# A change to a kernel

A Trainium2 kernel in raw Bass. Each change is traced through the code before it is run; then its result is given, and at the end why.

## The inputs

From the reference program:

~~~python
D_MODEL = 1024
BATCH = 1
SEQ = 256
DEPTH = 2
N_A_LAYERS = DEPTH // 2
N_B_LAYERS = DEPTH - N_A_LAYERS
QB = 128
DA_HEAD_DIM = 64
DA_HEADS = D_MODEL // (2 * DA_HEAD_DIM)
DA_QK = DA_HEADS * 2 * DA_HEAD_DIM
DA_V = DA_HEADS * 2 * DA_HEAD_DIM
DA_IN = 2 * DA_QK + DA_V + DA_V
LAMBDA_INIT = tuple(0.8 - 0.6 * math.exp(-0.3 * l) for l in range(N_A_LAYERS))
SB_HEAD_DIM = 64
SB_HEADS = D_MODEL // SB_HEAD_DIM
SB_W = SB_HEADS * SB_HEAD_DIM
SB_IN = SB_W + SB_W
ROPE_THETA = 500000.0
ROT_DIM = DA_HEAD_DIM // 4
RMS_EPS = 1e-6
N_AB_LAYERS = (DEPTH + 1) // 2
N_C_LAYERS = DEPTH // 2
M_HEADS = 4
M_QK_DIM = 64
M_V_DIM = 128
M_CHUNK = 64
GATE_SOFTCAP = 15.0
G_HEADS = 4
G_K_DIM = 128
G_V_DIM = 128
G_CHUNK = 64
SHORT_CONV = 4
C_HEADS = 8
C_K_DIM = D_MODEL // C_HEADS
C_V_DIM = D_MODEL // C_HEADS
C_CHUNK = 32
D_FF = 2816
FFN_CONV = 3
EPS = 1e-6
M_QK = M_HEADS * M_QK_DIM
M_V = M_HEADS * M_V_DIM
G_QK = G_HEADS * G_K_DIM
G_V = G_HEADS * G_V_DIM
def setup_inputs(seed=0):
    out = dict(first_inputs(seed))
    for name, value in second_inputs(seed + 1).items():
        if name != "x":
            out[name + "_2"] = value
    return out
def setup_inputs(seed=0):
    import zlib
    import numpy as np
    out = dict(_drawn_inputs(seed))
    spreads = {}
    factors = {'a_q_norm': 3.567,
     'a_k_norm': 3.083,
     'a_lk2': 8.0,
     'a_subln': 2.781,
     'kv_norm': 4.094,
     'b_norm': 3.904,
     'norm_gains_2': 3.275,
     'ab_m_norm_2': 8.0,
     'ab_g_a_log_2': 8.0,
     'ab_g_dt_bias_2': 3.098,
     'ab_g_norm_2': 8.0,
     'c_lb_logits_2': 8.0,
     'c_norm_2': 8.0,
     'ffn_conv_b_2': 8.0}
    for name, (base, spread) in spreads.items():
        noise = np.random.default_rng([zlib.crc32(name.encode()), seed]).standard_normal(out[name].shape)
        drawn = base * np.exp(spread * noise) if base else spread * noise
        out[name] = __import__('jax').numpy.asarray(drawn.astype(out[name].dtype))
    for name, factor in factors.items():
        out[name] = (out[name] * factor).astype(out[name].dtype)
    return out
~~~

## The kernel

This version passes the check below. Parts that the changes do not touch are left out, as marked.

~~~python
import itertools
import math
import numpy as np
import concourse.bass as bass
from concourse import mybir
F32 = mybir.dt.float32
F32R = mybir.dt.float32r
I32 = mybir.dt.int32
ALU = mybir.AluOpType
ACT = mybir.ActivationFunctionType
AX = mybir.AxisListType
P = 128
D = 1024
S = 256
ST = S // P
KT = D // P
NC = 512
EPS = 1e-6
DA_HEADS, DA_DIM = 8, 64
SB_HEADS, SB_DIM = 16, 64
M_HEADS, G_HEADS, C_HEADS = 4, 4, 8
D_FF = 2816
FT = D_FF // P
# ... lines 24 to 27 left out
PK = 2
PIECE = PK * NC
RAW, SPLIT, AHEAD = 6, 3, 2
SCR = 13312
AB_MQK, AB_MV, AB_MO, AB_MG, AB_GQKV, AB_GG, AB_GAB = 0, 512, 1024, 1536, 1544, 3080, 3592
ROW = {}
def _rows():
    at = 0
    for name, n in [("a_norm", 8), ("kv_norm", 8), ("b_norm", 8), ("subln", 1), ("n00", 8), ("n02", 8),
                    ("n10", 8), ("n12", 8), ("m_norm", 4), ("g_norm", 4), ("c_norm", 8), ("lb", 16),
                    ("conv_m", 16)]:
        ROW[name] = at
        at += n
    assert at <= P
    ROW["conv_g"] = P
    for l in range(2):
# ... lines 44 to 50 stand in the diff
    for name, n in [("ident", P), ("causal_neg", P), ("cos", ST * ROT // 2), ("sin", ST * ROT // 2), ("upper", P),
                    ("after", P), ("sb_neg", P), ("neg_ones", P), ("ones", P), ("sb_mask", 3 * P), ("sb_bias", 3 * P),
                    ("levels", P * len(LEVELS)), ("select", 4 * P)]:
        CONST[name] = (at, n)
        at += n
    return at
N_CONST = _const()
FIRST_CONST = CONST["upper"][0]
def constant_table():
    t = np.zeros((P, N_CONST), np.float32)
    r, c = np.arange(P)[:, None], np.arange(P)[None, :]
    def put(name, value):
        at, n = CONST[name]
        t[:, at:at + n] = value
    put("ident", r == c)
    put("upper", r <= c)
    put("after", r > c)
    put("sb_neg", -(r >= c).astype(np.float32))
    put("neg_ones", -1.0)
    put("ones", 1.0)
    put("causal_neg", np.where(c <= r, 0.0, NEG))
    strict = (r < c).astype(np.float32)
    full = np.ones((P, P), np.float32)
    put("sb_mask", np.concatenate([strict, full, strict], 1))
    put("sb_bias", np.where(np.concatenate([strict, full, strict], 1) > 0, 0.0, NEG))
    put("levels", np.concatenate([(r // (2 * n) == c // (2 * n)) & (r // n % 2 == 0) & (c // n % 2 == 1)
                                  for n in LEVELS], 1))
    half = ROT // 2
    inv = np.power(np.float32(ROPE_THETA), -np.arange(half, dtype=np.float32) / np.float32(half))
    ang = np.arange(S, dtype=np.float32)[:, None] * inv.astype(np.float32)[None, :]
    for name, f in (("cos", np.cos), ("sin", np.sin)):
        put(name, f(ang).astype(np.float32).reshape(ST, P, half).transpose(1, 0, 2).reshape(P, -1))
    sel = np.zeros((P, 4, P), np.float32)
    for h in range(4):
# ... lines 85 to 90 stand in the diff
    def __call__(self, *args, **kwargs):
        return self
class Engine:
    def __init__(self, nc, queue, name):
        self.queue, self.done, self.value = queue, nc.alloc_semaphore(f"{name}_done"), {}
# ... lines 96 to 98 left out
    def mark(self, *step):
        self.count += 1
        if step:
            self.value[step] = self.count
        return 1
    def also(self, *step):
        self.value[step] = self.count
    def wait_ge(self, other, *step):
        value = other.value.get(step, 1)
# ... lines 108 to 114 stand in the diff
    pool = Engine(nc, nc.gpsimd, "pool")
    sp = Engine(nc, nc.sync, "sp")
    def sb(name, *shape, dt=F32):
        return nc.alloc_sbuf_tensor(name, [P, *shape], dt)
    raw = [sb(f"raw{i}", PIECE) for i in range(RAW)]
    w_hi = [sb(f"w_hi{i}", PIECE, dt=F32R) for i in range(SPLIT)]
    w_lo = [sb(f"w_lo{i}", PIECE, dt=F32R) for i in range(SPLIT)]
# ... lines 122 to 127 left out
    scr = sb("scr", SCR)
    def over_scr(name, at, *shape):
        return nc.alloc_sbuf_tensor_at(name, [P, *shape], F32R, offset=scr_at + 4 * at)
    def over_big(name, at, *shape):
        return nc.alloc_sbuf_tensor_at(name, [P, *shape], F32R, offset=big_at + 4 * at)
    u_t = (sb("u_hi", KT, S, dt=F32R), over_scr("u_lo", SCR - 2048, KT, S))
    u2_t = (sb("u2_hi", KT, S, dt=F32R), over_scr("u2_lo", SCR - 4096, KT, S))
    y_t = (u2_t[0], u_t[1])
    hid = [(over_scr(f"hid_hi{i}", 2048 + i * 2 * S, S), over_scr(f"hid_lo{i}", 2048 + (2 * i + 1) * S, S))
           for i in range(2)]
# ... lines 138 to 145 stand in the diff
    def c_(name, lo=0, hi=None):
        at, n = CONST[name]
        return const[:, at + lo:at + (n if hi is None else hi)]
    def col(name, j=0):
        k = ROW[name]
        return cols[:, k + j:k + j + 1]
    def view(buf, at, *dims):
        n = 1
        for d in dims:
            n *= d
        v = buf[:, at:at + n]
        if len(dims) == 1:
            return v
        names = "abcd"[:len(dims)]
        return v.rearrange(f"p ({' '.join(names)}) -> p {' '.join(names)}",
                           **{m: d for m, d in zip(names[1:], dims[1:])})
    small_at = [0]
    def tiny(*dims):
        n = int(np.prod(dims))
        v = view(small, small_at[0], *dims)
        small_at[0] += n
        assert small_at[0] <= 1024
        return v
# ... lines 169 to 175 left out
    in_const, in_rows, in_gain, in_first = (nc.alloc_semaphore(n) for n in ("in_const", "in_rows", "in_gain",
                                                                           "in_first"))
    in_x = [nc.alloc_semaphore(f"in_x{t}") for t in range(ST)]
# ... lines 179 to 234 stand in the diff
                            ALU.subtract).then_inc(dve.done, dve.mark("lo", i))
    def pe_take():
        i = pe.turn
        pe.turn += 1
        pe.wait_ge(dve, "lo", i)
# ... lines 240 to 248 left out
    def tr(o, src, n=P):
        return pe.q.transpose(o, src, ident[0:n, 0:n])
    def pe_quarter(name, c, i, kind, src_t, u, pair, free=()):
        banks = [2 * pair, 2 * pair + 1]
        n, s = pe_take()
        hi, lo = (view(w[s], 0, PK, NC) for w in (w_hi, w_lo))
        pe.wait_ge(dve, u, "lo", i)
# ... lines 256 to 275 left out
    def pe_chunk(name, c, kind, src_t, u, pair, free=()):
        for i in range(4):
            pe_quarter(name, c, i, kind, src_t, u, pair, free)
    def act_token_half(name, c, dst, pair, norm=None):
# ... lines 280 to 284 left out
        act.q.activation(dst[:, 0], psum[:, 2 * pair, :], ACT.Copy, scale=scale).then_inc(
            act.done, act.mark("ev", name, c))
    def dve_token_half(name, c, dst, pair, norm=None):
        dve.wait_ge(pe, "half1", name, c)
        if norm:
            dve.wait_ge(act, "rstd", norm, 1)
            dve.q.tensor_scalar(dst[:, 1], psum[:, 2 * pair + 1, :], norm_rstd[norm][1], None, ALU.mult).then_inc(
                dve.done, dve.mark("ev", name, c))
        else:
            dve.q.tensor_copy(dst[:, 1], psum[:, 2 * pair + 1, :]).then_inc(dve.done, dve.mark("ev", name, c))
    def act_feature_half(name, c, dst, pair, scale=1.0):
# ... lines 296 to 298 left out
    def dve_feature_half(name, c, dst, pair, scale=1.0):
# ... lines 300 to 302 left out
    def evicted(name, c):
        return [(act, "ev", name, c), (dve, "ev", name, c)]
    eps1, eps4, eps64 = tiny(1), tiny(1), tiny(1)
    def act_rstd(sums, n, dst, *step, eps=eps1):
        act.wait_ge(pool, "eps")
        act.q.activation(dst, sums, ACT.Ln, scale=1.0 / n, bias=eps).then_inc(act.done, act.mark("ln", *step))
        act.wait_ge(act, "ln", *step)
        act.q.activation(dst, dst, ACT.Exp, scale=-0.5).then_inc(act.done, act.mark("rstd", *step))
    norm_sums = {n: [tiny(1) for _ in range(ST)] for n in ("na", "nb", "n00", "n02", "n10", "n12")}
    norm_rstd = {n: [tiny(1) for _ in range(ST)] for n in norm_sums}
    def act_norm(name, dsts, x_ready):
        sums, rstd = norm_sums[name], norm_rstd[name]
        act.q.preload_act_table_set("natural_log_exp_and_others")
        for t in range(ST):
            if x_ready is None:
                act.q.wait_ge(in_x[t], 16)
# ... lines 319 to 375 left out
    def pe_feature(name, src, kk, ready, bank=None):
# ... lines 377 to 387 left out
        for (hi, lo), gain in dsts:
# ... lines 389 to 392 left out
    def dve_feature(name, kk, dsts, bank=None):
        b = 4 + kk if bank is None else bank
        dve.wait_ge(act, "hi", name, kk)
        for (hi, lo), gain in dsts:
# ... lines 397 to 403 left out
        last.then_inc(dve.done, dve.mark(name, "lo", kk))
# ... lines 405 to 425 left out
    def dve_head_norm(name, dst, o, gates, heads, sq, ready):
# ... lines 427 to 429 left out
        for t in range(ST):
            dve.q.tensor_tensor(dst[:, t], o[:, t], gates[:, t], ALU.mult).then_inc(dve.done, dve.mark("gated", name, t))
# ... lines 432 to 439 left out
    def dve_add(name, c):
        for t in range(ST):
            dst = x_res[:, t, c * NC:(c + 1) * NC]
            dve.wait_ge(pe, f"half{t}", name, c)
            dve.q.tensor_tensor(dst, psum[:, 2 * c + t, :], dst, ALU.add).then_inc(
# ... lines 445 to 452 left out
    def act_add_normed(name, src, ready):
# ... lines 454 to 456 left out
        for t in range(ST):
            if t == 1:
                act.wait_ge(dve, "times_gain", name, 1)
            act.q.activation(normed[:, t, :], src[:, t, :], ACT.Square, accum_out=post_sums[name][:, t:t + 1]).then_inc(
# ... lines 461 to 463 left out
    def dve_add_normed(name, src, ready, gains, times_gain):
# ... lines 465 to 467 left out
        for t in (1, 0):
            if t == 0:
                dve.wait_ge(act, "square", name, 0)
            dve.q.tensor_tensor(times_gain[:, t, :], src[:, t, :], post_gain, ALU.mult).then_inc(
                dve.done, dve.mark("times_gain", name, t))
        dve.wait_ge(act, "rstd", name)
        for t in range(ST):
# ... lines 475 to 525 stand in the diff
            pe_feature("na", x_res, kk, [])
# ... lines 527 to 535 stand in the diff
        act_feature("na", 2, NA)
        act_feature("na", 3, NA)
        act_hi()
        for t in range(ST):
# ... lines 540 to 547 stand in the diff
        dve_feature("na", 2, NA)
# ... lines 549 to 584 stand in the diff
        sp.q.wait_ge(out_written, 16)
    A_COLS = (0, 2, 1, 3, 4, 5, 6, 7)
    proj = view(big, 0, ST, 4 * D)
    qk_sq = [view(scr, 6 * P + i * 1024, ST, NC) for i in range(2)]
    probs = [view(scr, 2816 + i * 768, 2, 384) for i in range(2)]
    mixed = [view(scr, 4352 + i * 384, 384) for i in range(2)]
    mixed_t = [view(scr, 5120 + i * 384, 384) for i in range(2)]
# ... lines 592 to 608 left out
    def a_chunk(c):
        return proj[:, :, A_COLS[c] * NC:(A_COLS[c] + 1) * NC]
    def a_groups(c):
        return a_chunk(c).rearrange("p t (g d) -> p t g d", d=DA_DIM)
    def a_feat(c):
        at = 4 * A_COLS[c]
# ... lines 615 to 621 stand in the diff
        c = 3 + n // 4
        pe_quarter("A", c, n % 4, "tokens", u_t, "na", 0, a_evicted(c - 1))
# ... lines 624 to 635 left out
    def dve_a_quarter(n):
        dve_lo()
        if n % 4 == 3 and n < 12:
            dve_token_half("A", 3 + n // 4, a_chunk(3 + n // 4), 0, "na")
# ... lines 640 to 648 stand in the diff
            pe.wait_ge(act, "A.mixT", 1)
        for t in range(ST):
            for j in range(4):
                last = tr(psum[:, b + t, j * P:(j + 1) * P], a_chunk(c)[:, t, j * P:(j + 1) * P])
        last.then_inc(pe.done, pe.mark("A.turned", c))
    def act_a_square(c):
        for step in evicted("A", c):
# ... lines 656 to 665 left out
    def act_a_turned(c):
        act.wait_ge(pe, "A.turned", c)
        act.q.activation(a_feat(c)[:, :, 0:P], b4(A_TURN_BANK[c]), ACT.Copy, scale=qk_col[:, c % 2:c % 2 + 1]).then_inc(
# ... lines 669 to 677 left out
    def dve_a_rope(c):
        x = a_groups(c)
        if c % 2:
            dve.wait_ge(act, "rstd", "A.qk", c)
            dve.q.tensor_tensor(x, x, qk_rstd[:, c].unsqueeze(3).broadcast_to([P, ST, 8, DA_DIM]), ALU.mult).then_inc(
# ... lines 683 to 732 left out
    def act_a_mixed(h):
        act.wait_ge(pe, "A.mix_turned", h)
        if h >= 2:
            act.wait_ge(pe, "A.value", h - 2)
# ... lines 737 to 775 left out
    def dve_a_out(h):
        dve.wait_ge(pe, "A.value", h)
        dve.q.tensor_tensor(ao_tok[:, :, h * P:(h + 1) * P], bo[:, 0:S].rearrange("p (t n) -> p t n", t=ST),
                            inv[:, h, :, 0].unsqueeze(2).broadcast_to([P, ST, P]), ALU.mult).then_inc(
# ... lines 780 to 801 left out
    def dve_a_pair_norm(e):
# ... lines 803 to 805 left out
        dve.q.tensor_tensor(y, y, ao_rstd[:, e].unsqueeze(3).broadcast_to([P, ST, 2, P]), ALU.mult).then_inc(
# ... lines 807 to 810 left out
    def pe_a_out(n):
        c, i = A_OUT[n]
        free = a_evicted(7) if c == 0 else [(act, "A.mixT", DA_HEADS - 1), (dve, "A.out", DA_HEADS - 1)]
        pe_quarter("Ao", c, i, "tokens", u2_t, "ya", c, free)
# ... lines 815 to 826 stand in the diff
                pe_a_turn(0)
        pe_a_turn(1)
# ... lines 829 to 861 left out
    def act_a():
        for _ in range(4):
# ... lines 864 to 869 left out
        act.q.wait_ge(in_first, 32)
# ... lines 871 to 884 left out
        act.wait_ge(dve, "A.qk_col")
# ... lines 886 to 928 left out
        for _ in range(3):
# ... lines 930 to 933 left out
    def dve_a_lambda():
        dve.wait_ge(act, "A.lam_e")
        dve.q.tensor_tensor(neg_lam, lam_e[:, 1:2], lam_e[:, 0:1], ALU.subtract).then_inc(
            dve.done, dve.mark("A.neg_lam"))
# ... lines 938 to 944 stand in the diff
        last.then_inc(dve.done, dve.mark("A.qk_col"))
        for i, (name, half) in enumerate((("cos", 0), ("sin", 1), ("sin", 0), ("cos", 1))):
            last = dve.q.tensor_tensor(
                turns[:, :, i], c_(name).rearrange("p (t d) -> p t d", t=ST).unsqueeze(1).broadcast_to([P, 2, ST, 8]),
                qk_gain[:, :, 8 * half:8 * half + 8].unsqueeze(2).broadcast_to([P, 2, ST, 8]), ALU.mult)
        last.then_inc(dve.done, dve.mark("A.turns"))
        dve.q.tensor_tensor(lam_p, lam_in[:, 0:4:2, :], lam_in[:, 1:4:2, :], ALU.mult).then_inc(
# ... lines 952 to 954 left out
    def dve_a():
        for _ in range(4):
            dve_lo()
        dve_token_half("A", 0, a_chunk(0), 0, "na")
# ... lines 959 to 961 left out
        dve_lo()
        dve_a_rope(0)
# ... lines 964 to 981 stand in the diff
        dve_lo()
        dve_token_half("A", 2, a_chunk(2), 0, "na")
# ... lines 984 to 1078 left out
    lbm, lbe, lbs, lb, q_scale = tiny(8), tiny(2, 8), tiny(8), tiny(8), tiny(8)
    lg = cols[:, ROW["lb"]:ROW["lb"] + 16].rearrange("p (l k) -> p l k", l=2)
    def act_lower_bounds():
# ... lines 1082 to 1088 stand in the diff
            dve.done, dve.mark("C.lb0"))
        dve.wait_ge(act, "C.lb")
        dve.q.tensor_tensor(lbs, lbe[:, 0, :], lbe[:, 1, :], ALU.add).then_inc(dve.done, dve.mark("C.lb1"))
# ... lines 1092 to 1094 left out
        dve.q.tensor_tensor(lbe, lbe, lbs.unsqueeze(1).broadcast_to([P, 2, 8]), ALU.mult).then_inc(
            dve.done, dve.mark("C.lb3"))
        dve.wait_ge(dve, "C.lb3")
        dve.q.tensor_tensor(lb, lbe[:, 0, :], lbe[:, 1, :], ALU.add).then_inc(dve.done, dve.mark("C.lb4"))
        dve.wait_ge(dve, "C.lb4")
        dve.q.tensor_tensor(lb, lb, lbe[:, 0, :], ALU.subtract).then_inc(dve.done, dve.mark("C.lb5"))
        dve.wait_ge(dve, "C.lb5")
        dve.q.tensor_scalar(lb, lb, 0.0, None, ALU.max).then_inc(dve.done, dve.mark("C.lb6"))
        dve.wait_ge(dve, "C.lb6")
        dve.q.tensor_scalar(q_scale, lb, -1.0, 1.0, ALU.mult, ALU.add).then_inc(dve.done, dve.mark("C.lb7"))
        dve.wait_ge(dve, "C.lb7")
        dve.q.tensor_scalar(q_scale, q_scale, P ** -0.5, None, ALU.mult).then_inc(dve.done, dve.mark("C.lb"))
    def pe_b():
        pe.q.wait_ge(in_const, 16)
# ... lines 1109 to 1117 left out
        for step in range(HP + 3):
            hp = step - 3
            if 0 <= hp < HP:
# ... lines 1121 to 1132 left out
                last.then_inc(pe.done, pe.mark("B.value", hp))
            hp = step - 2
            if 0 <= hp < HP:
# ... lines 1136 to 1140 left out
                last.then_inc(pe.done, pe.mark("B.sum", hp))
# ... lines 1142 to 1161 left out
    def act_b():
        for c in range(4):
            for i in range(4):
                act_hi()
                if c == 0:
                    act.wait_ge(pe, "half1", "Ao", 1)
                    act.wait_ge(dve, "nb", "lo", i)
# ... lines 1169 to 1194 left out
        for _ in range(8):
# ... lines 1196 to 1198 left out
    def dve_b():
        dve.q.wait_ge(in_const, 16)
# ... lines 1201 to 1212 left out
        for step in range(HP + 3):
            hp = step - 3
            if 0 <= hp < HP:
                dve.wait_ge(pe, "B.value", hp)
# ... lines 1217 to 1219 left out
            if 0 <= hp < HP:
                dve.wait_ge(pe, "B.sum", hp)
                if hp >= 2:
                    dve.wait_ge(pe, "B.value", hp - 2)
# ... lines 1224 to 1226 left out
            if 0 <= hp < HP:
                i = hp % 2
                dve.wait_ge(act, "B.ln", hp)
                if hp >= 2:
                    dve.wait_ge(pe, "B.sum", hp - 2)
# ... lines 1232 to 1245 left out
        for _ in range(6):
# ... lines 1247 to 1301 left out
    def over_heads(v):
        return v.unsqueeze(2).broadcast_to([P, 4, P])
    def ab_evicted(c):
        return [(dve, "ev", "AB", c)] if c < 4 else [(act, "ev", "AB", c)] if c > 4 else evicted("AB", c)
    AB_FREE = {0: [(dve, "Bo", "x0", 0), (dve, "Bo", "x0", 1)], 1: [(dve, "Bo", "x", 0), (dve, "Bo", "x", 1)]}
    def pe_ab_quarter(c, i):
# ... lines 1308 to 1314 stand in the diff
        dve.wait_ge(act, "AB.gate_w")
        dve.q.tensor_tensor(gate_lo[:, :, :], gate_w[:, :, :], gate_hi[:, :, :].bitcast(F32), ALU.subtract).then_inc(
            dve.done, dve.mark("AB.gate_w"))
    def pe_gate_rows():
        pe.wait_ge(dve, "AB.gate_w")
        for k in range(KT):
            if k % 2 == 0:
                pe.wait_ge(dve, "n00", "lo", k // 2)
# ... lines 1323 to 1328 left out
    def pe_gate_tokens():
        pe.wait_ge(dve, "AB.g_row")
        for t in range(ST):
            last = tr(psum[:, 5, t * 16:(t + 1) * 16], g_row[0:16, t * P:(t + 1) * P], 16)
# ... lines 1333 to 1340 stand in the diff
                                              gate_bias, ALU.mult, ALU.add)
        last.then_inc(dve.done, dve.mark("AB.g_tok"))
    def act_gates():
# ... lines 1344 to 1347 left out
        act.wait_ge(act, "AB.tanh")
        act.q.activation(f_soft, th[:, :, 4:8], ACT.Exp, scale=-15.0).then_inc(act.done, act.mark("AB.f_exp"))
        act.q.activation(a_pos, g_tok[:, :, 8:12], ACT.Abs).then_inc(act.done, act.mark("AB.a_abs"))
# ... lines 1351 to 1357 stand in the diff
    def dve_gates():
        dve.wait_ge(act, "AB.b_exp")
        dve.q.tensor_scalar(beta, beta, 1.0, None, ALU.add).then_inc(dve.done, dve.mark("AB.b_one"))
# ... lines 1361 to 1427 left out
    def act_tap3(c):
        tiles, taps, stride, base = CONV[c]
        act.wait_ge(dve, "ev", "AB", c)
        for f in range(4):
            act.q.activation(cv[:, tiles + f, :], raw_cv[c % 2][:, f, :], ACT.Copy,
                             scale=col(taps, 3 * stride + base + f)).then_inc(act.done, act.mark("tap3", c, f))
    def dve_taps_of(c, fs):
        tiles, taps, stride, base = CONV[c]
        for tap in (2, 1, 0):
            back = 3 - tap
            for f in fs:
                if tap == 2:
                    dve.wait_ge(act, "tap3", c, f)
                else:
                    dve.wait_ge(dve, "tap", c, tap + 1, f)
                dst = cv[:, tiles + f, :]
                dve.q.scalar_tensor_tensor(dst[:, back:], raw_cv[c % 2][:, f, 0:S - back],
                                           col(taps, tap * stride + base + f), dst[:, back:], ALU.mult,
                                           ALU.add).then_inc(dve.done, dve.mark("tap", c, tap, f))
# ... lines 1447 to 1458 left out
    def pool_v_add(n):
# ... lines 1460 to 1463 left out
        dst = gv[:, :, n + 1:]
        pool.q.tensor_tensor(dst, dst, taps_out[n % 2][:, :, 0:S - n - 1], ALU.add).then_inc(
# ... lines 1466 to 1563 left out
    def pe_k_t():
        pe.wait_ge(dve, "AB.at", 1)
# ... lines 1566 to 1629 left out
    def pool_cm(i):
        if i == 0:
            for q in range(2):
                pool.wait_ge(dve, "AB.at", q)
# ... lines 1634 to 1638 left out
        pool.q.tensor_tensor(cm[i % 2], at_, level_mask(i).unsqueeze(1).broadcast_to([P, 8, P]), ALU.mult).then_inc(
# ... lines 1640 to 1709 left out
    def dve_m_gated():
# ... lines 1711 to 1713 left out
        dve.q.scalar_tensor_tensor(by_head(ym[:, :, 0:NC]), by_head(o_gate), 1.0, hm, ALU.add, ALU.mult).then_inc(
# ... lines 1715 to 1721 left out
    def dve_m_heads():
# ... lines 1723 to 1725 left out
        dve.q.tensor_tensor(y, y, head_rstd["M"].unsqueeze(3).broadcast_to([P, ST, 4, P]), ALU.mult).then_inc(
# ... lines 1727 to 1730 left out
    def dve_g_gated(t):
        dve.wait_ge(act, "ev", "AB", 6)
        dve.wait_ge(*((dve, "AB.o", 1) if t else (act, "AB.o", 0)))
        dve.q.tensor_tensor(by_head(ym[:, :, NC:])[:, t], o_raw[:, t], by_head(g_gate)[:, t], ALU.mult).then_inc(
            dve.done, dve.mark("gated", "G", t))
    def dve_g_sums(t):
        sums = head_sums["G"][:, t, :]
        dve.wait_ge(act, "square", "G", t)
        dve.q.tensor_reduce(sums, g_sq[:, t], AX.X, ALU.add).then_inc(dve.done, dve.mark("sum", "G", t))
        dve.wait_ge(dve, "sum", "G", t)
# ... lines 1741 to 1846 left out
    def pe_ab():
        def quarter(n):
            pe_ab_quarter(n // 4, n % 4)
# ... lines 1850 to 1928 left out
    def act_ab():
        def table(name):
# ... lines 1931 to 2028 left out
        for _ in range(3):
# ... lines 2030 to 2123 left out
        for _ in range(3):
            dve_lo()
        dve_mix_end(0, "ab")
    def pool_ab():
# ... lines 2128 to 2130 left out
        pool.q.wait_ge(in_const, 16)
# ... lines 2132 to 2147 left out
        pool.q.tensor_tensor(attn, attn, c_("upper").unsqueeze(1).broadcast_to([P, 8, P]), ALU.mult).then_inc(
# ... lines 2149 to 2180 left out
    def pe_up(l, j):
        for part in range(2):
            n, s = pe_take()
            hi, lo = (view(w[s], 0, 2, KT // 2, P) for w in (w_hi, w_lo))
            pe.wait_ge(dve, f"n{l}2", "lo", 2 * part + 1)
# ... lines 2186 to 2197 left out
    def act_up(l, j):
        act_hi()
        act_hi()
        act.wait_ge(pe, "up", l, j)
# ... lines 2202 to 2207 left out
    def dve_up(l, j):
# ... lines 2209 to 2211 left out
        for tap in (1, 0):
            back = 2 - tap
            for i in range(2):
                if tap == 0:
                    dve.wait_ge(dve, "tap1", l, j, i)
                dve.q.scalar_tensor_tensor(conv[j % 2][:, i, back:], psum[:, j % 2, i * S:(i + 1) * S - back],
                                           col(f"tap{tap}_{l}", j + i * FT), conv[j % 2][:, i, back:], ALU.mult,
                                           ALU.add).then_inc(dve.done, dve.mark(f"tap{tap}", l, j, i))
# ... lines 2220 to 2275 left out
    for n in LEVELS[1:]:
        at = 2048 if n == 2 else at + 4096 // n
# ... lines 2278 to 2282 left out
    GB = 1024
# ... lines 2284 to 2302 left out
    def act_silu_halves(c):
        for b in range(2):
            act.wait_ge(pe, f"half{b}", "C", c)
            dst = c_dst(c)[:, 2 * b:2 * b + 2, :] if c < 4 else c_dst(c)[:, b]
            src = psum[:, 2 * (c % 2 if c < 4 else 0) + b, :]
# ... lines 2308 to 2313 left out
        before = ("C.kept", i - 3, g) if m >= 6 else ("C.diag", (m - 2) // 2) if m >= 2 else ("n10", "lo", 3)
# ... lines 2315 to 2331 left out
    def pe_c_level(i, g):
        n = LEVELS[i]
        b, before = c_bank(i, g)
# ... lines 2335 to 2340 left out
        for j in range(8):
            at = GB * g + P * j
# ... lines 2343 to 2345 left out
    def pe_c_across(g):
        b, before = c_bank(len(LEVELS), g)
# ... lines 2348 to 2350 left out
        for j in range(4):
            at = GB * g + S * j
            last = mm(psum[:, b, P * j:P * j + P], kd_f[:, at:at + P], qd[:, at + P:at + S])
        last.then_inc(pe.done, pe.mark("C.level", len(LEVELS), g))
    def dve_c_right(i, g):
# ... lines 2356 to 2360 left out
        dst = c_pair(qd, n, g, 1)
        dve.q.tensor_tensor(dst, dst, c_whole(n, g, 0), ALU.mult).then_inc(dve.done, dve.mark("C.right", i, g))
    def pool_c_left(i, g):
# ... lines 2364 to 2369 left out
        dst = c_pair(kd_f, n, g, 0)
        pool.q.tensor_tensor(dst, dst, c_whole(n, g, 1), ALU.mult).then_inc(pool.done, pool.mark("C.left", i, g))
    def dve_c_kept(i, g):
# ... lines 2373 to 2378 left out
        dst = group_att(g).rearrange("p j (b two n) -> p (j b) two n", two=2, n=n)[:, :, 1, :].rearrange(
            "p (j b) n -> p j b n", j=8)
        mask = level_mask(i).rearrange("p (b two n) -> p b two n", two=2, n=n)[:, :, 1, :]
        src = psum[:, c_bank(i, g)[0], :].rearrange("p (j b n) -> p j b n", j=8, n=n)
        dve.q.copy_predicated(dst, mask.bitcast(I32).unsqueeze(1).broadcast_to([P, 8, P // (2 * n), n]), src).then_inc(
            dve.done, dve.mark("C.kept", i, g))
    def act_c_kept(i, g):
# ... lines 2386 to 2388 left out
        src = psum[:, c_bank(i, g)[0], :].rearrange("p (j b n) -> p j b n", j=8, n=n)
# ... lines 2390 to 2444 left out
        for _ in range(4):
# ... lines 2446 to 2455 left out
        for _ in range(4):
# ... lines 2457 to 2504 left out
        for _ in range(4):
# ... lines 2506 to 2516 left out
        for _ in range(3):
# ... lines 2518 to 2584 left out
        sp_program()
    all_programs()
# ... lines 2587 to 2610 stand in the diff
~~~

## The check

Each version is built for the chip and then run in the instruction-level simulator with its race detector on. The run must end, and the outputs must be finite and agree with the reference within bounds. A version can fail by a data race, a semaphore race, a deadlock, NaN or inf, wrong values, a read of memory that it has not written, or a refusal by the build. The simulator fills memory that was never written with NaN and refuses most reads of bytes that still belong to an earlier tile.

## Change 1, to the kernel above

~~~diff
--- before.py
+++ after.py
@@ -44,7 +44,6 @@
         for i, name in enumerate(("tap0", "tap1", "tap2", "bias")):
             ROW[f"{name}_{l}"] = (2 + 2 * l + i // 2) * P + (i % 2) * 2 * FT
 _rows()
-ROW_COUNTS = [105, 48, 88, 88, 88, 88]
 CONST = {}
 def _const():
     at = 0
@@ -85,6 +84,94 @@
         sel[h, h] = 1.0
     put("select", sel.reshape(P, -1))
     return t
+PAR = {}
+def _par():
+    at = 0
+    for name, n in [("qk_gain", 2 * DA_DIM), ("lam_in", 4 * DA_DIM), ("gate_bias", 16), ("a_log", 4), ("qk_col", 2)]:
+        PAR[name] = (at, n)
+        at += n
+    return at
+N_PAR = _par()
+FFN_LAG = 1
+def small_parameters(a):
+    cols, par = np.zeros((P, 6 * P), np.float32), np.zeros((P, N_PAR), np.float32)
+    def put(name, value):
+        v = value.reshape(-1, P)
+        cols[:, ROW[name]:ROW[name] + v.shape[0]] = v.T
+    put("a_norm", a["a_norm"][0])
+    put("kv_norm", a["kv_norm"])
+    put("b_norm", a["b_norm"][0])
+    put("subln", a["a_subln"][0])
+    for l in range(2):
+        put(f"n{l}0", a["norm_gains_2"][l, 0])
+        put(f"n{l}2", a["norm_gains_2"][l, 2])
+    put("m_norm", a["ab_m_norm_2"][0])
+    put("g_norm", a["ab_g_norm_2"][0])
+    put("c_norm", a["c_norm_2"][0])
+    put("lb", a["c_lb_logits_2"])
+    put("conv_m", a["ab_conv_m_2"][0])
+    put("conv_g", a["ab_conv_g_2"][0])
+    for l in range(2):
+        for tap in range(3):
+            put(f"tap{tap}_{l}", a["ffn_conv_w_2"][l, tap])
+        put(f"bias_{l}", a["ffn_conv_b_2"][l])
+    def across(name, at, value):
+        i = PAR[name][0] + at
+        par[:, i:i + value.shape[0]] = value
+    for i, name in enumerate(("a_q_norm", "a_k_norm")):
+        across("qk_gain", i * DA_DIM, a[name][0])
+        par[:, PAR["qk_col"][0] + i] = np.tile(a[name][0], 2)
+    for i, name in enumerate(("a_lq1", "a_lk1", "a_lq2", "a_lk2")):
+        across("lam_in", i * DA_DIM, a[name][0])
+    across("gate_bias", 0, a["ab_m_gate_bias_2"][0].reshape(-1))
+    across("gate_bias", 8, a["ab_g_dt_bias_2"][0])
+    across("a_log", 0, a["ab_g_a_log_2"][0])
+    wab = a["ab_w_in_2"][0]
+    gates = np.concatenate([wab[:, AB_MG:AB_MG + 8], wab[:, AB_GAB:AB_GAB + 8]], 1)
+    return cols, par, np.ascontiguousarray(gates.reshape(KT, P, 16).transpose(1, 0, 2).reshape(P, -1))
+A_OUT = [(0, 0), (0, 1), (1, 0), (1, 1), (0, 2), (0, 3), (1, 2), (1, 3)]
+def weight_pieces(a):
+    pieces = []
+    def quarter(w, col, i):
+        pieces.append(w[i * PK * P:(i + 1) * PK * P, col:col + NC].reshape(PK, P, NC).transpose(1, 0, 2))
+    def chunks(w, first, n):
+        for c in range(n):
+            for i in range(4):
+                quarter(w, first + c * NC, i)
+    def out(w):
+        for c, i in A_OUT:
+            quarter(w, c * NC, i)
+    def up(l, j):
+        w = a["ffn_w_up_2"][l].reshape(KT, P, 2, D_FF)[:, :, :, j * P:(j + 1) * P]
+        for k in (0, KT // 2):
+            pieces.append(w[k:k + KT // 2].transpose(1, 2, 0, 3))
+    def ffn(l):
+        for j in range(FT + FFN_LAG):
+            if j < FT:
+                up(l, j)
+            if j >= FFN_LAG:
+                pieces.append(a["ffn_w_down_2"][l, (j - FFN_LAG) * P:(j - FFN_LAG + 1) * P])
+    wa, wb, wab, wc = a["a_w_in"][0], a["b_w_in"][0], a["ab_w_in_2"][0], a["c_w_in_2"][0]
+    for c in (0, 2, 1, 3, 4, 5, 6, 7):
+        chunks(wa, c * NC, 1)
+    out(a["a_w_out"][0])
+    chunks(a["w_kv"], 0, 2)
+    chunks(wb, 0, 2)
+    chunks(a["w_kv"], D, 2)
+    chunks(wb, D, 2)
+    out(a["b_w_out"][0])
+    for c in (1, 0, 2):
+        chunks(wab, AB_GQKV + c * NC, 1)
+    chunks(wab, AB_MQK, 3)
+    chunks(wab, AB_GG, 1)
+    out(a["ab_w_out_2"][0])
+    ffn(0)
+    chunks(wc, D, 2)
+    chunks(wc, 0, 2)
+    chunks(wc, 2 * D, 4)
+    chunks(a["c_w_out_2"][0], 0, 2)
+    ffn(1)
+    return np.stack([p.reshape(P, PIECE) for p in pieces])
 class Silent:
     def __getattr__(self, name):
         return self
@@ -108,7 +195,7 @@
         if self.met.get(other.done.name, 0) < value:
             self.met[other.done.name] = value
             self.q.wait_ge(other.done, value)
-def build(nc, a, out, table):
+def build(nc, a, out):
     pe = Engine(nc, nc.tensor, "pe")
     act = Engine(nc, nc.scalar, "act")
     dve = Engine(nc, nc.vector, "dve")
@@ -138,8 +225,7 @@
     const = sb("const", N_CONST)
     cols = sb("cols", 6 * P)
     post_gain = feat[:, 0:4, :].rearrange("p a b -> p (a b)")
-    qk_gain = sb("qk_gain", 2, DA_DIM)
-    lam_in = sb("lam_in", 4, DA_DIM)
+    par = sb("par", N_PAR)
     small = sb("small", 1024)
     gate_w = sb("gate_w", KT, 16)
     psum = nc.alloc_psum_tensor("psum", [P, 8, NC], F32)
@@ -179,56 +265,20 @@
     in_gate_w, in_post_gain, out_written = (nc.alloc_semaphore(n) for n in ("in_gate_w", "in_post_gain",
                                                                            "out_written"))
     arrived = [nc.alloc_semaphore(f"arrived{i}") for i in range(RAW)]
-    def chunk_pieces(w, first, n):
-        w3 = w.rearrange("(k p) n -> p k n", p=P)
-        return [[(lambda r, k=k, c=c: view(r, 0, PK, NC),
-                  w3[:, k:k + PK, first + c * NC:first + (c + 1) * NC])]
-                for c in range(n) for k in range(0, KT, PK)]
-    def up_pieces(l, j):
-        w_up = a["ffn_w_up_2"][l, :, :].rearrange("(k p) n -> p k n", p=P)
-        kh = KT // 2
-        return [[(lambda r, i=i: view(r, i * kh * P, kh, P), w_up[:, k:k + kh, i * D_FF + j * P:i * D_FF + (j + 1) * P])
-                 for i in range(2)] for k in (0, kh)]
-    def down_piece(l, j):
-        return [[(lambda r: r[:, 0:D], a["ffn_w_down_2"][l, j * P:(j + 1) * P, :])]]
-    def ffn_pieces(l):
-        order = up_pieces(l, 0)
-        for j in range(1, FT):
-            order += up_pieces(l, j) + down_piece(l, j - 1)
-        return order + down_piece(l, FT - 1)
-    wa, wkv, wb = a["a_w_in"][0, :, :], a["w_kv"], a["b_w_in"][0, :, :]
-    wab, wc = a["ab_w_in_2"][0, :, :], a["c_w_in_2"][0, :, :]
-    plan = sum((chunk_pieces(wa, c * NC, 1) for c in (0, 2, 1, 3, 4, 5, 6, 7)), [])
-    A_OUT = [(0, 0), (0, 1), (1, 0), (1, 1), (0, 2), (0, 3), (1, 2), (1, 3)]
-    def out_pieces(w):
-        chunks = [chunk_pieces(w, c * NC, 1) for c in range(2)]
-        return [chunks[c][i] for c, i in A_OUT]
-    plan += out_pieces(a["a_w_out"][0, :, :])
-    plan += chunk_pieces(wkv, 0, 2) + chunk_pieces(wb, 0, 2) + chunk_pieces(wkv, D, 2) + chunk_pieces(wb, D, 2)
-    plan += out_pieces(a["b_w_out"][0, :, :])
-    plan += chunk_pieces(wab, AB_GQKV + NC, 1) + chunk_pieces(wab, AB_GQKV, 1) + chunk_pieces(wab, AB_GQKV + 2 * NC, 1)
-    plan += chunk_pieces(wab, AB_MQK, 3) + chunk_pieces(wab, AB_GG, 1)
-    plan += out_pieces(a["ab_w_out_2"][0, :, :]) + ffn_pieces(0)
-    plan += chunk_pieces(wc, D, 2) + chunk_pieces(wc, 0, 2) + chunk_pieces(wc, 2 * D, 4)
-    plan += chunk_pieces(a["c_w_out_2"][0, :, :], 0, 2) + ffn_pieces(1)
-    transfers = [0] * RAW
-    landed = []
-    for i, piece in enumerate(plan):
-        transfers[i % RAW] += len(piece)
-        landed.append(16 * transfers[i % RAW])
+    n_pieces = a["pieces"].shape[0]
     def act_hi():
         i = act.turn
         act.turn += 1
-        if i >= len(plan):
+        if i >= n_pieces:
             return
-        act.q.wait_ge(arrived[i % RAW], landed[i])
+        act.q.wait_ge(arrived[i % RAW], 16 * (i // RAW + 1))
         if i >= SPLIT:
             act.wait_ge(pe, "used", i - SPLIT)
         act.q.activation(w_hi[i % SPLIT][:, :], raw[i % RAW][:, :], ACT.Copy).then_inc(act.done, act.mark("hi", i))
     def dve_lo():
         i = dve.turn
         dve.turn += 1
-        if i >= len(plan):
+        if i >= n_pieces:
             return
         dve.wait_ge(act, "hi", i)
         dve.q.tensor_tensor(w_lo[i % SPLIT][:, :], raw[i % RAW][:, :], w_hi[i % SPLIT][:, :].bitcast(F32),
@@ -475,51 +525,12 @@
             dve.wait_ge(dve, "times_gain", name, t)
             dve.q.scalar_tensor_tensor(x_res[:, t, :], times_gain[:, t, :], post_rstd[name][:, t:t + 1], x_res[:, t, :],
                                        ALU.mult, ALU.add).then_inc(dve.done, dve.mark(name, "x", t))
-    rows = [view(scr, i * P, P) for i in range(6)]
-    def as_rows(src):
-        return src.rearrange("(r c) -> r c", c=P)
-    def row_fetches():
-        found = []
-        def put(name, src, n):
-            k = ROW[name]
-            found.append((rows[k // P][k % P:k % P + n, :], as_rows(src)))
-        put("kv_norm", a["kv_norm"], 8)
-        put("b_norm", a["b_norm"][0, :], 8)
-        put("subln", a["a_subln"][0, :], 1)
-        for l in range(2):
-            put(f"n{l}0", a["norm_gains_2"][l, 0, :], 8)
-            put(f"n{l}2", a["norm_gains_2"][l, 2, :], 8)
-        put("m_norm", a["ab_m_norm_2"][0, :], 4)
-        put("g_norm", a["ab_g_norm_2"][0, :], 4)
-        put("c_norm", a["c_norm_2"][0, :], 8)
-        put("lb", a["c_lb_logits_2"].rearrange("l c -> (l c)"), 16)
-        put("conv_m", a["ab_conv_m_2"][0, :, :].rearrange("t c -> (t c)"), 16)
-        put("conv_g", a["ab_conv_g_2"][0, :, :].rearrange("t c -> (t c)"), 48)
-        for l in range(2):
-            for tap in range(3):
-                put(f"tap{tap}_{l}", a["ffn_conv_w_2"][l, tap, :], 2 * FT)
-            put(f"bias_{l}", a["ffn_conv_b_2"][l, :], 2 * FT)
-        return found
-    gate_bias, a_log, qk_col = tiny(16), tiny(4), tiny(2)
-    def gain_fetches():
-        def across(src):
-            return src.rearrange("(a n) -> a n", a=1).broadcast_to([P, src.shape[0]])
-        found = [(qk_gain[:, i, :], across(a[n][0, :])) for i, n in enumerate(("a_q_norm", "a_k_norm"))]
-        found += [(lam_in[:, i, :], across(a[n][0, :])) for i, n in enumerate(("a_lq1", "a_lk1", "a_lq2", "a_lk2"))]
-        found += [(qk_col[at:at + DA_DIM, i:i + 1], a[n][0, :].rearrange("(n a) -> n a", a=1))
-                  for i, n in enumerate(("a_q_norm", "a_k_norm")) for at in (0, DA_DIM)]
-        for i, src in enumerate((a["ab_m_gate_bias_2"][0, 0, :], a["ab_m_gate_bias_2"][0, 1, :],
-                                 a["ab_g_dt_bias_2"][0, :])):
-            found.append((gate_bias[:, 4 * i:4 * i + 4], across(src)))
-        found.append((a_log, across(a["ab_g_a_log_2"][0, :])))
-        return found
-    row_loads, gain_loads = row_fetches(), gain_fetches()
-    rows_in, gains_in = 16 * len(row_loads), 16 * len(gain_loads)
+    qk_gain, lam_in = (view(par, PAR[name][0], n, DA_DIM) for name, n in (("qk_gain", 2), ("lam_in", 4)))
+    gate_bias, a_log, qk_col = (view(par, *PAR[name]) for name in ("gate_bias", "a_log", "qk_col"))
     def gain_of(name):
         return lambda k: col(name, k)
     def pe_start():
         pe.q.wait_ge(in_first, 32)
-        tr(psum[:, 0, 0:8], rows[0][0:8, :], 8).then_inc(pe.done, pe.mark("cols0"))
         for t in range(ST):
             pe.q.wait_ge(in_x[t], 16)
         for kk in range(4):
@@ -527,9 +538,9 @@
     NA = [(u_t, gain_of("a_norm"))]
     def act_start():
         act.q.dma_start(x_res[:, 0, :], a["x"][0, 0:P, :]).then_inc(in_x[0], 16)
-        act.q.dma_start(const[:, 0:FIRST_CONST], table[:, 0:FIRST_CONST]).then_inc(in_first, 16)
+        act.q.dma_start(const[:, 0:FIRST_CONST], a["table"][:, 0:FIRST_CONST]).then_inc(in_first, 16)
         act.q.preload_act_table_set("natural_log_exp_and_others")
-        act.wait_ge(dve, "cols0")
+        act.q.wait_ge(in_first, 32)
         act_feature("na", 0, NA)
         act_feature("na", 1, NA)
         act_hi()
@@ -540,8 +551,7 @@
             act.q.wait_ge(in_x[t], 16)
         act_rms("na", None)
     def dve_start():
-        dve.wait_ge(pe, "cols0")
-        dve.q.tensor_copy(cols[:, 0:8], psum[:, 0, 0:8]).then_inc(dve.done, dve.mark("cols0"))
+        dve.q.wait_ge(in_first, 32)
         dve_feature("na", 0, NA)
         dve_feature("na", 1, NA)
         dve_lo()
@@ -549,36 +559,29 @@
         dve_feature("na", 3, NA)
         dve_lo()
     def pool_start():
-        w3 = wab.rearrange("(k p) n -> p k n", p=P)
-        pool.q.memset(gate_bias[:, 12:16], 0.0).then_inc(pool.done, pool.mark("gate_bias"))
         pool.q.memset(eps1, EPS)
         pool.q.memset(eps4, 4 * EPS)
         pool.q.memset(eps64, DA_DIM * EPS).then_inc(pool.done, pool.mark("eps"))
-        for t in range(ST):
-            pool.q.wait_ge(in_x[t], 16)
-        pool.q.dma_start(gate_w[:, :, 0:8], w3[:, :, AB_MG:AB_MG + 8]).then_inc(in_gate_w, 16)
-        pool.q.dma_start(gate_w[:, :, 8:16], w3[:, :, AB_GAB:AB_GAB + 8]).then_inc(in_gate_w, 16)
     def sp_program():
         sp.q.dma_start(x_res[:, 1, :], a["x"][0, P:2 * P, :]).then_inc(in_x[1], 16)
-        sp.q.dma_start(rows[0][0:8, :], as_rows(a["a_norm"][0, :])).then_inc(in_first, 16)
-        rest = iter(row_loads)
-        for i, piece in enumerate(plan):
+        sp.q.dma_start(cols[:, 0:8], a["cols"][:, 0:8]).then_inc(in_first, 16)
+        for i in range(n_pieces):
             if i == 1:
                 for t in range(ST):
                     sp.q.wait_ge(in_x[t], 16)
-            elif i == 4:
-                for dst, src in gain_loads:
-                    sp.q.dma_start(dst, src).then_inc(in_gain, 16)
-            elif 6 <= i < 11:
-                for dst, src in itertools.islice(rest, 8):
-                    sp.q.dma_start(dst, src).then_inc(in_rows, 16)
-            elif i == 12:
-                sp.q.dma_start(const[:, FIRST_CONST:], table[:, FIRST_CONST:]).then_inc(in_const, 16)
             if i >= RAW:
                 sp.wait_ge(act, "hi", i - RAW)
                 sp.wait_ge(dve, "lo", i - RAW)
-            for dst, src in piece:
-                sp.q.dma_start(dst(raw[i % RAW]), src).then_inc(arrived[i % RAW], 16)
+            sp.q.dma_start(raw[i % RAW][:, :], a["pieces"][i, :, :]).then_inc(arrived[i % RAW], 16)
+            if i == 4:
+                sp.q.dma_start(par[:, :], a["par"]).then_inc(in_gain, 16)
+            elif i == 8:
+                sp.q.dma_start(cols[:, 8:], a["cols"][:, 8:]).then_inc(in_rows, 16)
+            elif i == 12:
+                sp.q.dma_start(const[:, FIRST_CONST:], a["table"][:, FIRST_CONST:]).then_inc(in_const, 16)
+            elif i == 16:
+                sp.q.dma_start(gate_w[:, :, :].rearrange("p k n -> p (k n)"), a["gate_w"]).then_inc(
+                    in_gate_w, 16)
         sp.wait_ge(dve, "f1", "x", 0)
         sp.wait_ge(dve, "f1", "x", 1)
         sp.q.dma_start(out.rearrange("b (t p) n -> p (b t) n", p=P), x_res[:, :, :]).then_inc(out_written, 16)
@@ -615,7 +618,7 @@
         return feat[:, at:at + 4, :]
     def a_pair(c):
         return c if c < 2 else 0
-    A_BEFORE = {0: [(dve, "cols0")], 1: [(dve, "cols0")], 2: evicted("A", 0)}
+    A_BEFORE = {0: [], 1: [], 2: evicted("A", 0)}
     def a_evicted(c):
         return [(act, "ev", "A", c)] if c >= 6 else evicted("A", c)
     def pe_a_quarter(n):
@@ -640,9 +643,7 @@
     def pe_a_turn(c):
         b = A_TURN_BANK[c]
         pe.wait_ge(dve, "A.rope", c)
-        if c < 2:
-            pe.wait_ge(dve, "cols", 5)
-        elif c == 2:
+        if c == 2:
             for step in evicted("A", 1):
                 pe.wait_ge(*step)
         else:
@@ -815,12 +816,6 @@
     def pe_a():
         for c in range(2):
             pe_chunk("A", c, "tokens", u_t, "na", a_pair(c), A_BEFORE[c])
-        pe.q.wait_ge(in_rows, rows_in)
-        for i, n in enumerate(ROW_COUNTS):
-            pe.wait_ge(dve, "na", "lo", i % 4)
-            if i >= 4:
-                pe.wait_ge(dve, "cols", i - 4)
-            tr(psum[:, 4 + i % 4, 0:n], rows[i][0:n, :], n).then_inc(pe.done, pe.mark("cols", i))
         for i in range(4):
             pe_quarter("A", 2, i, "tokens", u_t, "na", 0, A_BEFORE[2])
             if i == 0:
@@ -938,7 +933,7 @@
         dve.wait_ge(dve, "A.neg_lam")
         dve.q.tensor_scalar(neg_lam, neg_lam, LAMBDA_INIT, None, ALU.subtract).then_inc(dve.done, dve.mark("A.lam"))
     def dve_a_parameters():
-        dve.q.wait_ge(in_gain, gains_in)
+        dve.q.wait_ge(in_gain, 16)
         dve.q.wait_ge(in_first, 32)
         for at in (0, 64):
             last = dve.q.memset(qk_col[at:at + ROT, :], 1.0)
@@ -964,18 +959,13 @@
         dve_lo()
         dve_lo()
         dve_token_half("A", 1, a_chunk(1), 1, "na")
-        for i, n in enumerate(ROW_COUNTS):
-            skip = 8 if i == 0 else 0
-            dve.wait_ge(pe, "cols", i)
-            dve.q.tensor_copy(cols[:, i * P + skip:i * P + n], psum[:, 4 + i % 4, skip:n]).then_inc(
-                dve.done, dve.mark("cols", i))
         dve_lo()
         dve_a_sum(1)
         dve_lo()
         dve_a_rope(1)
         dve_lo()
         dve_a_lambda()
-        dve.wait_ge(dve, "cols", 0)
+        dve.q.wait_ge(in_rows, 16)
         dve.q.tensor_scalar(sub_gain, col("subln"), 1.0 - LAMBDA_INIT, None, ALU.mult).then_inc(
             dve.done, dve.mark("A.sub_gain"))
         dve_a_turned(0)
@@ -1082,7 +1072,7 @@
         act.wait_ge(dve, "C.lb0")
         act.q.activation(lbe, lbe, ACT.Exp).then_inc(act.done, act.mark("C.lb"))
     def dve_lower_bounds():
-        dve.wait_ge(dve, "cols", 5)
+        dve.q.wait_ge(in_rows, 16)
         dve.q.tensor_tensor(lbm, lg[:, 0, :], lg[:, 1, :], ALU.max).then_inc(dve.done, dve.mark("C.lbm"))
         dve.wait_ge(dve, "C.lbm")
         dve.q.tensor_tensor(lbe, lg, lbm.unsqueeze(1).broadcast_to([P, 2, 8]), ALU.subtract).then_inc(
@@ -1308,7 +1298,7 @@
         free = AB_FREE.get(c) or ab_evicted(5 if c == 6 else c - 2)
         pe_quarter("AB", c, i, "features" if c < 4 else "tokens", u_t, "n00", AB_PAIR[c], free)
     def act_gate_w():
-        act.q.wait_ge(in_gate_w, 32)
+        act.q.wait_ge(in_gate_w, 16)
         act.wait_ge(dve, "B.gated", 1)
         act.q.activation(gate_hi[:, :, :], gate_w[:, :, :], ACT.Copy).then_inc(act.done, act.mark("AB.gate_w"))
     def dve_gate_w():
@@ -1333,8 +1323,7 @@
         last.then_inc(pe.done, pe.mark("AB.g_tok"))
     def dve_gate_tokens():
         dve.wait_ge(pe, "AB.g_tok")
-        dve.q.wait_ge(in_gain, gains_in)
-        dve.wait_ge(pool, "gate_bias")
+        dve.q.wait_ge(in_gain, 16)
         for t in range(ST):
             dve.wait_ge(act, "rstd", "n00", t)
             last = dve.q.scalar_tensor_tensor(g_tok[:, t, :], psum[:, 5, t * 16:(t + 1) * 16], norm_rstd["n00"][t],
@@ -1351,7 +1340,7 @@
         act.q.activation(beta, g_tok[:, :, 12:16], ACT.Exp, scale=-1.0).then_inc(act.done, act.mark("AB.b_exp"))
         act.wait_ge(act, "AB.a_abs")
         act.q.activation(a_pos, a_pos, ACT.Exp, scale=-1.0).then_inc(act.done, act.mark("AB.a_exp"))
-        act.q.wait_ge(in_gain, gains_in)
+        act.q.wait_ge(in_gain, 16)
         act.q.activation(ea, a_log, ACT.Exp).then_inc(act.done, act.mark("AB.ea"))
         act.wait_ge(act, "AB.f_exp")
         act.q.activation(f_soft, f_soft, ACT.Ln, bias=1.0).then_inc(act.done, act.mark("AB.f_ln"))
@@ -2587,24 +2576,17 @@
     for engine in (pe, act, dve, pool, sp):
         engine.begin(engine.queue)
     all_programs()
-_INS = ["x", "a_norm", "a_w_in", "a_w_out", "a_q_norm", "a_k_norm", "a_lq1", "a_lk1", "a_lq2", "a_lk2", "a_subln",
-        "kv_norm", "w_kv", "b_norm", "b_w_in", "b_w_out", "norm_gains_2", "ab_w_in_2", "ab_conv_m_2",
-        "ab_m_gate_bias_2", "ab_m_norm_2", "ab_conv_g_2", "ab_g_a_log_2", "ab_g_dt_bias_2", "ab_g_norm_2",
-        "ab_w_out_2", "c_w_in_2", "c_lb_logits_2", "c_norm_2", "c_w_out_2", "ffn_w_up_2", "ffn_conv_w_2",
-        "ffn_conv_b_2", "ffn_w_down_2"]
 def kernel(**inputs):
     import concourse.bacc as bacc
     from concourse.bass_utils import run_bass_kernel_spmd
     nc = bacc.Bacc("TRN2", target_bir_lowering=False, num_devices=1)
-    arrays, aps = {}, {}
-    for name in _INS:
-        arr = np.ascontiguousarray(inputs[name])
-        arrays[f"in_{name}"] = arr
-        aps[name] = nc.dram_tensor(f"in_{name}", arr.shape, mybir.dt.from_np(arr.dtype), kind="ExternalInput").ap()
-    tab = constant_table()
-    arrays["in_table"] = tab
-    table = nc.dram_tensor("in_table", tab.shape, F32, kind="ExternalInput").ap()
+    cols, par, gate_w = small_parameters(inputs)
+    arrays = {"in_x": inputs["x"], "in_norm_gains_2": inputs["norm_gains_2"], "in_pieces": weight_pieces(inputs),
+              "in_table": constant_table(), "in_cols": cols, "in_par": par, "in_gate_w": gate_w}
+    arrays = {name: np.ascontiguousarray(arr) for name, arr in arrays.items()}
+    aps = {name[3:]: nc.dram_tensor(name, arr.shape, mybir.dt.from_np(arr.dtype), kind="ExternalInput").ap()
+           for name, arr in arrays.items()}
     out = nc.dram_tensor("out_x", (1, S, D), F32, kind="ExternalOutput").ap()
-    build(nc, aps, out, table)
+    build(nc, aps, out)
     r = run_bass_kernel_spmd(nc, [arrays], core_ids=[0])
     return r.results[0]["out_x"]
~~~

### Trace

1. Hunks in order.
- `ROW_COUNTS` goes.
- `PAR`, `small_parameters`, a module-level `A_OUT` and `weight_pieces` arrive; these are host layout.
- `build` loses `table`.
- SBUF `par` [128, 406] replaces `qk_gain` and `lam_in`.
- The plan of DMA pieces becomes `a["pieces"]`; `arrived` thresholds change.
- `row_fetches`, `gain_fetches` and the `rows` views over `scr` go; five views of `par` come.
- `pe_start` loses the bank 0 transpose; act and dve wait `in_first` instead of `cols0`.
- `pool_start` loses the gate DMAs and one memset.
- `sp_program` has one DMA per piece, plus `par`, `cols[:, 8:]`, const and `gate_w` after pieces 4, 8, 12, 16.
- `A_BEFORE`, `pe_a_turn`, `pe_a` and `dve_a` lose the `cols` steps.
- `in_gain`, `in_rows` and `in_gate_w` waits become 16.
- `kernel` feeds seven arrays.

2. Piece order. The old plan was A chunks (0,2,1,3,4,5,6,7), out, kv 0, wb 0, kv D, wb D, out, GQKV 1,0,2, MQK 3, GG, out, ffn 0, wc D, 0, 2D, c_out, ffn 1. `weight_pieces` appends the same sequence. In `ffn`, j=0 gives up 0; j=1 gives up 1, down 0; j=21 gives up 21, down 20; j=22 gives down 21. That equals `ffn_pieces`. The total is 32+8+32+8+28+8+66+32+8+66 = 288.

3. Piece contents. `quarter` takes rows i*256 to i*256+256, reshapes to (2,128,512) and transposes to (p,k,n), which is the old `"(k p) n -> p k n"` at k=2i. For `up`, (KT,P,2,D_FF) sliced to 4 tiles and transposed `(1, 2, 0, 3)` gives (p, half, k, n); the old view put half i at offset `i * kh * P` = 512i, then k, then n. These are equal. Down is a [128,1024] row block, as before. Each becomes [128,1024], matching `raw[i % RAW][:, :]`.

4. `arrived`. Piece i is the (i//6+1)-th DMA on its slot, each with `then_inc(..., 16)`. Piece 0 waits 16, piece 6 waits 32, piece 287 (slot 5) waits 768. Can two DMAs of one slot be in flight and mix counts? The page on DMA in the Trainium skill warns that a shared semaphore can be filled by a later DMA's early completions. Piece i+6 is issued only after `sp.wait_ge(act, "hi", i - RAW)` and the `lo` wait, and hi follows the full count. No mixing.

5. `in_first` gets 16 from sp's `cols[:, 0:8]` and 16 from act's const DMA. All three early waiters ask 32, the full sum, so neither can be partial. Act issues its DMA before its wait, and sp issues before any wait, so no cycle. `cols` 0..7 hold `a_norm` by `put`: `v.T` places row r of the (8,128) reshape into column r, which is what the transpose produced.

6. Rest of `cols`. For tap0 of layer 1, ROW is 4*128 and the 5632 values give 44 columns; bias_1 is at 5*128+44. conv_g is 48 columns at 128. `lb` gives 16. All agree with the old row positions. The second DMA covers 8:768, disjoint from the first.

7. Who orders readers of `cols[:, 8:]`? PE's `in_rows` wait is gone, and so is PE's wait for `cols` 5. Dve now has `dve.q.wait_ge(in_rows, 16)` just before `sub_gain` reads `col("subln")`. `dve_lower_bounds` waits directly. Could act use a norm gain in B unguarded? In `act_b` the visible wait for `dve, "nb", "lo", i` guards the hi step, and chunk Ao on which B's input rests uses `pe_quarter(..., "ya", ...)`, waiting dve steps that come after dve's `in_rows` wait. Later convolution tap readers wait on `(dve, "ev", "AB", c)`, later still on dve's queue. The semaphore chain covers them.

8. Can the `in_rows` wait deadlock? The DMA comes after piece 8 is issued, which needs hi 2 and lo 2. Dve runs two visible `dve_lo` calls in `dve_start` and four at the start of `dve_a`, so lo 2 is well before the wait. Hi 2 needs no `used` step, since `i >= SPLIT` begins at 3. No cycle. `par` after piece 4 needs only `in_x`. Const after piece 12 needs hi/lo 6; its visible waiters are in `pe_b`, `dve_b` and `pool_ab`, past that point. `gate_w` after piece 16 needs hi/lo 10; its waiter follows `B.gated`.

9. PSUM after the removed waits. Bank 0 had the `cols0` transpose, so `A_BEFORE` 0 guarded against dve's copy. Nothing now touches banks 0-3 before chunk 0 in the printed start, so empty lists are enough there. `pe_a_turn(0)` and `(1)` lose the wait for `cols` 5. `A_TURN_BANK` is left out. If they use banks 4-7, the earlier users are the `na` features in `4 + kk`. Has their reading ended? `pe_quarter` has `pe.wait_ge(dve, u, "lo", i)` for i 0..3, and `dve_feature` waits `act, "hi", name, kk` before its last op marks lo. Both readers are done by the first chunk. If they used banks 2 and 3, the printed `A.rope` wait for the same chunk and the eviction would matter, but the dropped wait concerned only banks 4-7. Closed.

10. `par` layout: qk_gain 0..127, lam_in 128..383, gate_bias 384..399, a_log 400..403, qk_col 404..405. `view(par, 0, 2, 64)` and `view(par, 128, 4, 64)` have the old shapes; `view(par, *PAR[name])` passes (at, n), giving plain slices. `np.tile(..., 2)` of 64 values fills 128 partitions, as the two old half-loads did. gate_bias 0..7 is the flattened (2,4) bias, 8..11 dt_bias, 12..15 zero, so the pool memset is not needed.

11. Races on `par`: dve's `memset(qk_col[at:at+ROT, :], 1.0)` writes inside the DMA's range, but after `dve.q.wait_ge(in_gain, 16)`, the sole DMA's full count. Act reads it after `A.qk_col`. `a_log` is read after act's own `in_gain` wait; `gate_bias` after dve's.

12. `gate_w`: host (KT,P,16) transposed to (p,k,n) matches the flattened destination, and one DMA makes 16 the full count. Dve's subtraction follows act's mark. Pool's `eps` mark stays on the last of the memsets, so only its count changes.

13. Names and space. `aps` keys are x, norm_gains_2, pieces, table, cols, par, gate_w; all printed uses match, and `A_OUT` is now global. Left-out uses of removed names cannot be seen. The SBUF tensors' sizes grow by 1624-1536 = 88 bytes a partition, and PSUM not at all. DMA operands are HBM to SBUF with equal shapes and no cast.

14. Weighing: no fault appears. The riskiest new access is the `cols[:, 8:]` DMA read by several engines with a wait on dve alone; dve's `in_rows` wait before `A.sub_gain` closes it through later dve steps. Small doubt remains over the unseen lines. The forecast is a pass.

Verdict before the run: it passes the check (chance of passing: 90 in 100).

### Result

The version deadlocked.

~~~text
DeadlockException: Deadlock detected!
simulate(): machine quiescent with 54 timeline(s) still parked — deadlock:
  core 0 I-10216: parked on SemWait { wait: SyncWait { sync_type: semaphore, id: 102, ant_name: Some("dve_done"), wait_mode: sem_ge_imm, wait_value: Some(257), wait_reg: None }, receive_overhead_ns: 8 }
  core 0 I-10359: parked on SemWait { wait: SyncWait { sync_type: semaphore, id: 101, ant_name: Some("act_done"), wait_mode: sem_ge_imm, wait_value: Some(33), wait_reg: None }, receive_overhead_ns: 0 }
  core 0 I-197: parked on SemWait { wait: SyncWait { sync_type: semaphore, id: 101, ant_name: Some("act_done"), wait_mode: sem_ge_imm, wait_value: Some(57), wait_reg: None }, receive_overhead_ns: 29 }
~~~

## Trying a fix

The message, cut to three of 54 parked timelines, names no engine. I-197, parked on `act_done` 57, is likely PE in `pe_a_turn(0)`. The change deleted the `c < 2` branch and turned `elif c == 2:` into `if c == 2:`, so `c` 0 and 1 now fall into `else:` and wait for `(act, "A.mixT", 1)`. That step belongs to the head outputs, which need the turned q and k chunks that PE has yet to write, so a cycle closes. The waits for `act_done` 33 (likely sp at a `hi`) and `dve_done` 257 (likely pool) are followers. No other printed branch has this slip. The repair must leave `c` 0 and 1 with the rope wait alone and keep `A.mixT` for `c` above 2; narrowing the `else:` does exactly this.

~~~diff
--- before.py
+++ after.py
@@ -647,5 +647,5 @@
             for step in evicted("A", 1):
                 pe.wait_ge(*step)
-        else:
+        elif c > 2:
             pe.wait_ge(act, "A.mixT", 1)
         for t in range(ST):
~~~

Turns 0 and 1 then wait only for `A.rope`, and later turns keep their old waits, so the cycle is gone. The dropped `cols` wait guarded banks 4 to 7, whose earlier `na` readers finish before the first chunk's matmuls. No count or space changes. The remaining risk is a race hidden by the deadlock, chiefly a reader of `cols[:, 8:]` or `par` in a left-out line. A pass is likely. Chance of passing: 90 in 100.

The patched version passed the check.

The pass confirms that the `else:` wait was the fault; the patched version was not run on a chip. The patch cures it and gives up neither an overlap nor a part of the change. The run does not confirm which engines the parked waits belong to, which the try guessed. The forecast's "finish before the first chunk's matmuls" is false: `pe.wait_ge(dve, u, "lo", i)` takes the features in one quarter at a time.

## Why change 1 failed

The rule comes from the code: a queue runs in order, so it cannot wait on a value that its own later instructions must enable. `act_a_mixed` waits `act.wait_ge(pe, "A.mix_turned", h)`, and PE makes that step later on the same queue, likely in left-out lines. The line that marks `A.mixT` is left out too, so that it follows this wait is inferred; the patch takes away only this wait for `c` 0 and 1, and the deadlock goes. Before the change, the `c < 2` branch kept the first two turns away from the `else:`. A chip would hang as well; not run.

The trace in hindsight. Step 9 went wrong. It said "`pe_a_turn(0)` and `(1)` lose the wait for `cols` 5" and then examined only the reuse of PSUM banks. It did not run the new conditional for c = 0, though the hunk prints `if c == 2:` with the `else:` beneath it and the next printed line is `pe.wait_ge(act, "A.mixT", 1)`.

Step 1 also put this hunk down as only losing `cols` steps, though it gives c = 0 and c = 1 a new wait. Step 8 tried deadlock only for the `sp` transfers and the waits on their arrival. Step 14's "no fault appears" was therefore false. It named the `cols[:, 8:]` transfer as the riskiest access; the patched version leaves that untouched and passes. The counts recheck: 288 pieces, 406 columns of `par`, 88 bytes of growth in the tensors' sizes.

To carry over. When a change deletes a branch of an `if`/`elif`/`else` holding semaphore waits, run the remaining conditional for the values that branch served. Then ask whether any wait they now fall into needs work that comes later on the same queue.
